# A change to a kernel

A Trainium2 kernel in raw Bass. Each change is traced through the code before it is run; then its result is given, and at the end why.

## The inputs

From the reference program:

~~~python
D_MODEL = 1024
BATCH = 1
SEQ = 256
DEPTH = 1
DEC_BATCH = 8
DEC_SEQ = 16
PAST_LEN = 256
CHUNK = 64
META = 16
HEAD_DIM = 64
MIX_WIDTH = D_MODEL
FOX_WIDTH = MIX_WIDTH // 2
FOX_HEADS = FOX_WIDTH // HEAD_DIM
DIFF_WIDTH = MIX_WIDTH - FOX_WIDTH
DIFF_HEADS = DIFF_WIDTH // (2 * HEAD_DIM)
N_IN = 3 * FOX_WIDTH + FOX_HEADS + 3 * DIFF_WIDTH
SPLITS = [int(i) for i in np.cumsum([FOX_WIDTH, FOX_WIDTH, FOX_WIDTH, FOX_HEADS, DIFF_WIDTH, DIFF_WIDTH, DIFF_WIDTH])[:-1]]
ROPE_THETA = 10000.0
Q_BLOCK = 128
N_EXPERTS = 32
TOP_K = 4
D_FF = D_MODEL
SWIGLU_LIMIT = 7.0
SWIGLU_ALPHA = 1.702
MOE_BLOCK = 128
RMS_EPS = 1e-6
FORGET_BIAS_INIT = 3.0
GAIN_NOISE = 0.01
LAMBDA_STD = 0.1
ROUTER_BIAS_STD = 0.01
BIAS_STD = 0.01
kernel_name = 'fox_diff_hybrid_stream_step'
F32 = jnp.float32
_drawn_inputs = setup_inputs
def setup_inputs(seed: int = 0) -> dict:
    key = jax.random.key(seed)
    ks = iter(jax.random.split(key, 32))
    def normal(shape, scale=1.0):
        return scale * jax.random.normal(next(ks), shape, F32)
    def gain(shape):
        return 1.0 + GAIN_NOISE * normal(shape)
    return {
        'x_prompt': normal((BATCH, SEQ, D_MODEL)),
        'x_sample': normal((DEC_BATCH, DEC_SEQ, D_MODEL)),
        'cache_fox_k': normal((DEPTH, DEC_BATCH, PAST_LEN, FOX_HEADS, HEAD_DIM)),
        'cache_fox_v': normal((DEPTH, DEC_BATCH, PAST_LEN, FOX_HEADS, HEAD_DIM)),
        'cache_fox_logf': jax.nn.log_sigmoid(FORGET_BIAS_INIT + normal((DEPTH, DEC_BATCH, PAST_LEN, FOX_HEADS))),
        'cache_diff_k': normal((DEPTH, DEC_BATCH, PAST_LEN, DIFF_HEADS, 2 * HEAD_DIM)),
        'cache_diff_v': normal((DEPTH, DEC_BATCH, PAST_LEN, DIFF_HEADS, 2 * HEAD_DIM)),
        'meta_tokens': normal((META, D_MODEL)),
        'attn_norm': gain((DEPTH, D_MODEL)),
        'w_in': normal((DEPTH, D_MODEL, N_IN), D_MODEL ** -0.5),
        'b_forget': FORGET_BIAS_INIT + normal((DEPTH, FOX_HEADS), 0.1),
        'fox_q_norm': gain((DEPTH, HEAD_DIM)),
        'fox_k_norm': gain((DEPTH, HEAD_DIM)),
        'diff_q_norm': gain((DEPTH, HEAD_DIM)),
        'diff_k_norm': gain((DEPTH, HEAD_DIM)),
        'lambda_q1': normal((DEPTH, HEAD_DIM), LAMBDA_STD),
        'lambda_k1': normal((DEPTH, HEAD_DIM), LAMBDA_STD),
        'lambda_q2': normal((DEPTH, HEAD_DIM), LAMBDA_STD),
        'lambda_k2': normal((DEPTH, HEAD_DIM), LAMBDA_STD),
        'diff_out_norm': gain((DEPTH, 2 * HEAD_DIM)),
        'w_out': normal((DEPTH, MIX_WIDTH, D_MODEL), MIX_WIDTH ** -0.5),
        'ffn_norm': gain((DEPTH, D_MODEL)),
        'w_router': normal((DEPTH, D_MODEL, N_EXPERTS), D_MODEL ** -0.5),
        'b_router': normal((DEPTH, N_EXPERTS), ROUTER_BIAS_STD),
        'w_gate_up': normal((DEPTH, N_EXPERTS, D_MODEL, 2 * D_FF), D_MODEL ** -0.5),
        'b_gate_up': normal((DEPTH, N_EXPERTS, 2 * D_FF), BIAS_STD),
        'w_down': normal((DEPTH, N_EXPERTS, D_FF, D_MODEL), D_FF ** -0.5),
        'b_down': normal((DEPTH, N_EXPERTS, D_MODEL), BIAS_STD),
    }
def setup_inputs(seed=0):
    import zlib
    import numpy as np
    out = dict(_drawn_inputs(seed))
    spreads = {}
    factors = {'fox_q_norm': 8.0,
     'fox_k_norm': 5.135,
     'diff_k_norm': 3.351,
     'b_gate_up': 8.0,
     'b_down': 8.0}
    for name, (base, spread) in spreads.items():
        noise = np.random.default_rng([zlib.crc32(name.encode()), seed]).standard_normal(out[name].shape)
        drawn = base * np.exp(spread * noise) if base else spread * noise
        out[name] = __import__('jax').numpy.asarray(drawn.astype(out[name].dtype))
    for name, factor in factors.items():
        out[name] = (out[name] * factor).astype(out[name].dtype)
    return out
~~~

## The kernel

This version passes the check below. Parts that the changes do not touch are left out, as marked.

~~~python
import concourse.bass as bass
from concourse import mybir
from contextlib import ExitStack
F32 = mybir.dt.float32
I32 = mybir.dt.int32
U32 = mybir.dt.uint32
ACT = mybir.ActivationFunctionType
ALU = mybir.AluOpType
AX = mybir.AxisListType
D = 1024
META, SEQ, BATCH_D, NEW, PAST = 16, 256, 8, 16, 256
HD = 64
FOX_H, DIFF_H = 8, 4
W = 512
E, TOPK, FF = 32, 4, 1024
P = 128
KC = D // P
EPS = 1e-6
LAM_INIT = 0.8 - 0.6
NEG = -1.0e30
TILES = [(0, META), (META, P), (META + P, P), (META + 2 * P, P)]
NTOK = META + SEQ + P
NKEY_P = META + SEQ
NKEY_S = META + PAST + NEW
SLOTS = 64
PAIRS = E // 2
CHUNKS_OVER = 3 * P // SLOTS - 1
PIECES = 12
RING = 8
SLOT_W = 2048
PIECE_W = 4096
LEAD = 2
Y_BASE = 6
CONSTS = [("ident", 128), ("eye4", 32), ("smask", 16), ("ones", 128), ("iota", 64), ("own", 128), ("maps", 2),
          ("cumul", 130), ("cumul_s", 288), ("offs", 8), ("causal", 128), ("chunk", 128)]
def constants():
# ... lines 37 to 40 left out
    c["eye4"] = np.tile(np.eye(E), (4, 1))
# ... lines 42 to 44 left out
    before = ((i[:, None] < i[None, :]) * 1.0).astype(np.float32)
    c["ones"] = np.ones((P, P))
    c["iota"] = np.tile(np.arange(64.0), (P, 1))
# ... lines 48 to 56 left out
    c["offs"] = np.tile(np.arange(8.0) * SLOTS, (P, 1))
# ... lines 58 to 69 left out
def build(nc, io, out):
    ctx = ExitStack()
    with ctx:
        arena_t = ctx.enter_context(nc.sbuf_tensor("arena", [P, 53200], F32))
        arena = arena_t[:, :]
        psum = ctx.enter_context(nc.psum_tensor("psum", [P, 8 * 512], F32))
        banks = [psum[:, 512 * i:512 * (i + 1)] for i in range(8)]
        def sem(name):
            return ctx.enter_context(nc.semaphore(name))
        def at(off, n):
            return arena[:, off:off + n]
        def at3(off, a, b):
            return at(off, a * b).rearrange("p (a b) -> p a b", a=a)
        def slot(s, n=1):
            return at(s * SLOT_W, n * SLOT_W)
        def piece_slot(s):
            return at(s * PIECE_W, PIECE_W)
        base = RING * PIECE_W
        C = {}
# ... lines 89 to 94 left out
        def take(n):
            nonlocal cur
            cur += n
            return cur - n
# ... lines 99 to 109 left out
        stat = at(take(48), 48)
# ... lines 111 to 119 left out
        V = at(a0 + 7296, 2048).rearrange("p (t g n) -> p t g n", t=2, g=2)
# ... lines 121 to 133 left out
        rot = at(t0 + 3584, 256).rearrange("p (t c h) -> p t c h", t=4, c=2)
        ss8 = at3(t0 + 3840, 2, 8)
        vecs = at(a0 + 2048, 128)
        junk = at(t0, 1024)
# ... lines 138 to 144 left out
        XT = [at3(a0 + 6144 + 1024 * i, 8, P) for i in range(2)]
# ... lines 146 to 158 left out
        RK = at3(lf0, 3, E)
        GT = at3(lf0 + 96, 3, E)
        M = at3(lf0 + 192, 3, E)
# ... lines 162 to 164 left out
        OVI = at(hn0 + 2370, 164).bitcast(I32)
        IDX = at(hn0 + 2536, 8).bitcast(U32)
        own_e = [at(hn0 + 2544 + 128 * i, P) for i in range(2)]
        before = at(hn0 + 2800, P)
# ... lines 169 to 172 left out
        ident = C["ident"]
        s_const, s_rot, s_small, s_wff = sem("s_const"), sem("s_rot"), sem("s_small"), sem("s_wff")
        s_gx = sem("s_gx")
        s_vec, o_turned, o_copied, h_done = sem("s_vec"), sem("o_turned"), sem("o_copied"), sem("h_done")
        actT_done, actT_a, actT_v, down_done, rows_a, rows_v = [sem(n) for n in
            ("actT_done", "actT_a", "actT_v", "down_done", "rows_a", "rows_v")]
        s_x = [sem(f"s_x{t}") for t in range(4)]
        s_win = [sem(f"s_win{b}") for b in range(6)]
        s_wout = sem("s_wout")
        ring_in = [sem(f"ring_in{i}") for i in range(RING)]
        s_ck, s_cv = [sem("s_ck0"), sem("s_ck1")], [sem("s_cv0"), sem("s_cv1")]
        s_v3 = [sem("s_v3_0"), sem("s_v3_1")]
        s_lfc, s_lfn, s_lfout = sem("s_lfc"), sem("s_lfn"), sem("s_lfout")
        s_store = [sem("s_store0"), sem("s_store1")]
        s_vout = sem("s_vout")
        s_xr, s_wrt, s_bdn, s_bgu = sem("s_xr"), sem("s_wrt"), sem("s_bdn"), sem("s_bgu")
        s_bef, bs_ready = sem("s_bef"), sem("bs_ready")
        gates_ready, selg_ready, h_rc = sem("gates_ready"), sem("selg_ready"), sem("h_rc")
        cum_done, ncs_ready, lfT_done = sem("cum_done"), sem("ncs_ready"), sem("lfT_done")
        s_yout = sem("s_yout")
        v_step, a_step, g_step = sem("v_step"), sem("a_step"), sem("g_step")
        sq_done, ms_done, rt_done, xn_done = sem("sq_done"), sem("ms_done"), sem("rt_done"), sem("xn_done")
        vec_T, gcol_done, xT_done, hnT_a, hnT_v = sem("vec_T"), sem("gcol_done"), sem("xT_done"), sem("hnT_a"), sem("hnT_v")
        z_done, z_sq, z_ms, z_rt, z_read, z_out, z_copied = [sem(n) for n in
            ("z_done", "z_sq", "z_ms", "z_rt", "z_read", "z_out", "z_copied")]
        z_scaled, z_T, zT_copied, ff_done = sem("z_scaled"), sem("z_T"), sem("zT_copied"), sem("ff_done")
        gain_ready, zero_ready, meta_v = sem("gain_ready"), sem("zero_ready"), sem("meta_v")
        lg_v, lg_a, lf_ready, lam_v, lam_a, comb_ready = [sem(n) for n in
            ("lg_v", "lg_a", "lf_ready", "lam_v", "lam_a", "comb_ready")]
        kc_T, kc_v, kc_a, kc_g = sem("kc_T"), sem("kc_v"), sem("kc_a"), sem("kc_g")
        scored, maxed, exped, normed, turned, turn_copied, mixed, mix_copied = [sem(n) for n in
            ("scored", "maxed", "exped", "normed", "turned", "turn_copied", "mixed", "mix_copied")]
        d_sq, d_sum, d_ms, d_rt, d_done = sem("d_sq"), sem("d_sum"), sem("d_ms"), sem("d_rt"), sem("d_done")
        o_done, y_added, h_sq, h_ms, h_rt, h_n = [sem(n) for n in ("o_done", "y_added", "h_sq", "h_ms", "h_rt", "h_n")]
        h_T, hT_a, hT_v, logit_done, top_done, gate_done, route_done = [sem(n) for n in
            ("h_T", "hT_a", "hT_v", "logit_done", "top_done", "gate_done", "route_done")]
        rank_done, table_done = sem("rank_done"), sem("table_done")
        sel_ready, selT_done, selT_copied, xg_done, xg_a, xg_v, piece_done = [sem(n) for n in
            ("sel_ready", "selT_done", "selT_copied", "xg_done", "xg_a", "xg_v", "piece_done")]
        glu_ready, sig_ready, act_ready, scat_done = [sem(n) for n in
            ("glu_ready", "sig_ready", "act_ready", "scat_done")]
        e_step, p_step = sem("e_step"), sem("p_step")
        BLOCKS = [(512, "k", 0), (1024, "v", 0), (2056, "k", 1), (0, "q", 0), (1544, "q", 1), (2568, "v", 1)]
        META_BLOCKS = [0, 1, 2, 5]
        units = [(bi, kind, g, t) for bi, (_, kind, g) in enumerate(BLOCKS[:5]) for t in (1, 2, 3)]
        meta0 = len(units)
        units += [(bi, *BLOCKS[bi][1:], 0) for bi in META_BLOCKS]
        units += [(5, *BLOCKS[5][1:], t) for t in (1, 2, 3)]
        NU = len(units)
        def upto(pred, n):
            return sum(1 for x in units[:n] if pred(x))
        def rows_of(u):
            bi, _, _, t = units[u]
            b = 32 * META_BLOCKS.index(bi) if t == 0 else 0
            return slice(b, b + META) if t == 0 else slice(0, P)
        def wide_before(u):
            return [i for i in range(u) if units[i][3] != 0]
        def z_bank(u):
            return banks[7] if units[u][3] == 0 else banks[4 + len(wide_before(u)) % 2]
        def is_n(x):
            return x[1] != "v"
        def is_o(x):
            return x[1] != "v" or x[3] in (0, 3)
        def is_st(x):
            return is_o(x) and x[1] != "q"
        def free_zo(eng, u, o):
            before = o_before(u, o % 2)
            if before:
                i = before[-1]
                if is_n(units[i]):
                    eng.wait_ge(z_T, upto(is_n, i + 1))
                elif units[i][3] == 0:
                    eng.wait_ge(meta_v, 2 * (units[i][2] + 1))
                if stores_on(u, o % 2):
                    eng.wait_ge(s_store[o % 2], 16 * stores_on(u, o % 2))
        def last_of(bi):
            return max(i for i, x in enumerate(units) if x[0] == bi) + 1
        def o_before(u, parity):
            return [i for i in range(u) if is_o(units[i]) and upto(is_o, i) % 2 == parity]
        def stores_on(u, parity):
            return sum(1 for i in o_before(u, parity) if is_st(units[i]))
# ... lines 254 to 264 left out
        NA = len(att)
# ... lines 266 to 268 left out
        NT = len(turns)
        def turns_upto(i):
            return sum(1 for x in turns if x <= i)
        def key_tiles(x):
            if x["where"] == "p":
                return [(META + P * j, P, j) for j in range(x["qt"] + 1)] + [(0, META, 2)]
            return [(0, P, 0), (P, P, 1), (PAST, META + NEW, 2)]
        def piece_src(pair, r):
            e = pair * 2 + r % 2
            name, i = ("w_gate_up", r // 2) if r < 8 else ("w_down", (r - 8) // 2)
            rows_ = io[name][0, bass.ds(e, 1)].rearrange("a (p q) n -> p (a q n)", p=P)
            return rows_[:, PIECE_W * i:PIECE_W * (i + 1)]
        def over_slot(r):
            s = (r + LEAD) % RING
            return s, len([x for x in range(PIECES) if (x + LEAD) % RING == s]), r // RING
        block = ctx.enter_context(nc.Block())
        def run_pairs(eng, body):
            with eng.Fori(0, PAIRS // 2 - 1) as it:
                for u in range(2):
                    body(it, u, lambda k, c, u=u: it * (2 * k) + (u * k + c),
                         lambda k, c, u=u: it * (2 * k) + ((u + 1) * k + c))
            it = PAIRS // 2 - 1
            for u in range(2):
                body(it, u, lambda k, c, u=u: (2 * it + u) * k + c,
                     (lambda k, c, u=u: (2 * it + u + 1) * k + c) if u == 0 else None)
# ... lines 294 to 307 left out
        def _(sp):
# ... lines 309 to 316 left out
            def load_w_in(bi):
                c0 = BLOCKS[bi][0]
                sp.dma_start(slot(2 * bi, 2).rearrange("p (k n) -> p k n", k=8),
                             io["w_in"][0, :, c0:c0 + W].rearrange("(k p) n -> p k n", p=P)).then_inc(s_win[bi], 16)
# ... lines 321 to 326 left out
            for i, name in enumerate(("lambda_q1", "lambda_k1", "lambda_q2", "lambda_k2")):
                sp.dma_start(lamv[:, i], io[name][0].partition_broadcast(P)).then_inc(s_small, 16)
            sp.dma_start(rot.rearrange("p t c h -> p (t c h)"), io["rot"][:, :]).then_inc(s_rot, 16)
            sp.dma_start(b_rt, io["b_router"][0].partition_broadcast(P)).then_inc(s_small, 16)
            for bi in range(1, 6):
# ... lines 332 to 335 left out
            def load_cache(b, kv):
                i = b % 2
                for g, name in enumerate(("cache_fox_", "cache_diff_")):
                    sp.dma_start(cache[i][:, 2 * g + "kv".index(kv)],
                                 io[name + kv][0, b].rearrange("(t p) h d -> p t (h d)", p=P)
                                 ).then_inc((s_ck if kv == "k" else s_cv)[i], 16)
            def load_v3(b):
                for g, name in enumerate(("fox_v_s", "diff_v_s")):
                    sp.dma_start(v3[b % 2][META:META + NEW, g], out[name][0, b].rearrange("i h d -> i (h d)")
                                 ).then_inc(s_v3[b % 2], 16)
            load_cache(0, "k")
            load_cache(0, "v")
            for u, (bi, kind, g, t) in enumerate(units):
                r0, n = TILES[t]
                name = ("fox_", "diff_")[g] + kind
                if kind != "q":
                    dst = (out[name + "_p"][0, 0, r0:r0 + n].rearrange("r h d -> r (h d)") if t < 3 else
                           out[name + "_s"][0].rearrange("b i h d -> (b i) (h d)"))
                if kind == "k":
                    sp.wait_ge(z_out, upto(is_n, u + 1))
                    sp.dma_start(dst, zo[upto(is_o, u) % 2][rows_of(u)]).then_inc(s_store[upto(is_o, u) % 2], 16)
                elif kind == "v":
                    sp.wait_ge(z_copied, u + 1 - upto(is_n, u + 1))
                    src = V[:, t - 1, g] if t in (1, 2) else zo[upto(is_o, u) % 2][rows_of(u)]
                    which = s_vout if t in (1, 2) else s_store[upto(is_o, u) % 2]
                    sp.dma_start(dst, src).then_inc(which, 16)
                if u == 0:
# ... lines 363 to 413 left out
            def refill(it, j):
                q = (j + RING) % (2 * PIECES)
                sp.wait_ge(piece_done, it * (2 * PIECES) + (j + 1))
                pair = it * 2 + (2 if j + RING >= 2 * PIECES else 0) + q // PIECES
                s = (q + LEAD) % RING
                sp.dma_start(piece_slot(s), piece_src(pair, q % PIECES)).then_inc(ring_in[s], 16)
# ... lines 420 to 431 left out
                sp.dma_start(out["y_sample"].rearrange("b i n -> (b i) n")[:, cols], y[:, 2, cols]).then_inc(s_yout, 16)
            sp.wait_ge(s_yout, 64)
            sp.wait_ge(piece_done, PIECES * PAIRS)
            def over(p, r, at_):
                sp.wait_ge(piece_done, at_(PIECES, 0))
                for q in range(PIECES):
                    s, _, use = over_slot(q)
                    if use:
                        sp.wait_ge(piece_done, at_(PIECES, q - RING + 1))
                    sp.dma_start(piece_slot(s), piece_src(p, q)).then_inc(ring_in[s], 16)
                sp.wait_ge(y_added, at_(6, Y_BASE + 6))
                for t in range(2):
                    sp.dma_start(out["y_prompt"][0, P * t:P * (t + 1), :], y[:, t]).then_inc(s_yout, 16)
                sp.dma_start(out["y_sample"].rearrange("b i n -> (b i) n"), y[:, 2]).then_inc(s_yout, 16)
            over_blocks(sp, over)
        @block.gpsimd
        def _(g_):
            steps = [0]
            def link(ins):
                steps[0] += 1
                ins.then_inc(g_step, 1)
                g_.wait_ge(g_step, steps[0])
            for g in range(2):
                nc.gpsimd.memset(at(a0 + 5248 + 1024 * g, 1024), 0.0).then_inc(zero_ready, 1)
            g_.wait_ge(s_rot, 16)
            for u, (bi, kind, g, t) in enumerate(units):
                if kind == "v" or g == 0:
                    continue
                n = TILES[t][1]
                o = upto(is_o, u)
                rw = rows_of(u)
                zv = zg[rw].rearrange("p (h c d) -> p h c d", h=8, c=2)
                ov = zo[o % 2][rw].rearrange("p (h c d) -> p h c d", h=8, c=2)
                bv = rb[rw].rearrange("p (h c d) -> p h c d", h=8, c=2)
                cos = rot[rw, t, 0:1, :].unsqueeze(1).to_broadcast([n, 8, 2, 32])
                sin = rot[rw, t, 1:2, :].to_broadcast([n, 8, 32])
                g_.wait_ge(z_scaled, upto(is_n, u + 1))
                free_zo(g_, u, o)
                nc.gpsimd.tensor_tensor(ov, zv, cos, ALU.mult)
                nc.gpsimd.tensor_tensor(bv[:, :, 0], zv[:, :, 1], sin, ALU.mult)
                link(nc.gpsimd.tensor_tensor(bv[:, :, 1], zv[:, :, 0], sin, ALU.mult))
                nc.gpsimd.tensor_tensor(ov[:, :, 0], ov[:, :, 0], bv[:, :, 0], ALU.subtract)
                nc.gpsimd.tensor_tensor(ov[:, :, 1], ov[:, :, 1], bv[:, :, 1], ALU.add).then_inc(z_out, 1)
            g_.wait_ge(zT_copied, upto(is_n, NU))
            g_.wait_ge(s_store[1], 16 * stores_on(NU, 1))
            for s in range(2 * BATCH_D):
                b, g = s // 2, s % 2
                if s < 2:
                    nc.gpsimd.tensor_copy(kTc[g][:, :, PAST:PAST + META], kT[g][:, :, 0:META])
                else:
                    g_.wait_ge(scored, s_unit[s - 2] + 1)
                nc.gpsimd.tensor_copy(kTc[g][:, :, META + PAST:], kT[g][:, :, NKEY_P + NEW * b:NKEY_P + NEW * (b + 1)]
                                      ).then_inc(kc_g, 1)
                if g == 0:
                    if b == 0:
                        g_.wait_ge(maxed, 2 * FOX_H)
                    else:
                        g_.wait_ge(scored, s_unit[s - 2] + 1)
                    nc.gpsimd.tensor_copy(bs[0:64].rearrange("p (h i) -> p h i", h=8),
                                          ident[0:64, 8 * b:8 * b + 8].unsqueeze(2).to_broadcast([64, 8, NEW])
                                          ).then_inc(bs_ready, 1)
            def build_sel(u, pair, at_, r=None):
                n0 = [0]
                def lk(ins):
                    n0[0] += 1
                    ins.then_inc(p_step, 1)
                    g_.wait_ge(p_step, at_(n0[0]))
                    nc.gpsimd.tensor_tensor(stat[:, 42:43], stat[:, 43:44], stat[:, 43:44], ALU.add)
                lk(nc.gpsimd.tensor_copy(pRK[u], RK[:, :, bass.ds(pair * 2, 2)]))
                if r is not None:
                    lk(nc.gpsimd.tensor_copy(pO, C["offs"][:, bass.ds(r + 1, 1)]))
                    lk(nc.gpsimd.tensor_scalar(pRK[u], pRK[u], pO, None, ALU.subtract))
                for t in range(3):
                    for x in range(2):
                        cols = slice(SLOTS * x, SLOTS * (x + 1))
                        last = nc.gpsimd.tensor_scalar(sel[u][:, t, cols], C["iota"], pRK[u][:, t, x:x + 1], None, ALU.is_equal)
                last.then_inc(sel_ready, 1)
                nc.gpsimd.tensor_copy(own_e[u].rearrange("p (x s) -> p x s", x=2),
                                      C["eye4"][:, bass.ds(pair * 2, 2)].unsqueeze(2).to_broadcast([P, 2, SLOTS]))
                g_.wait_ge(gates_ready, 1)
                lk(nc.gpsimd.tensor_copy(pG[u], GT[:, :, bass.ds(pair * 2, 2)]))
                for t in range(3):
                    for x in range(2):
                        cols = slice(SLOTS * x, SLOTS * (x + 1))
                        last = nc.gpsimd.tensor_scalar(selg[u][:, t, cols], C["iota"], pRK[u][:, t, x:x + 1],
                                                       pG[u][:, t, x:x + 1], ALU.is_equal, ALU.mult)
                last.then_inc(selg_ready, 1)
            g_.wait_ge(table_done, 1)
            for u in range(2):
                build_sel(u, u, lambda c, u=u: 2 * u + c)
            with g_.Fori(0, PAIRS // 2 - 1) as it:
                for u in range(2):
                    g_.wait_ge(piece_done, it * (2 * PIECES) + (u * PIECES + 9))
                    build_sel(u, it * 2 + (u + 2), lambda c, u=u: it * 4 + (4 + 2 * u + c))
            def over(p, r, at_):
                g_.wait_ge(piece_done, at_(PIECES, 0))
                build_sel(0, p, lambda c: at_(4, c - 32), r)
            g_.wait_ge(gate_done, 4)
            over_blocks(g_, over)
        @block.scalar
        def _(ac):
            steps = [0]
            def link(ins):
                steps[0] += 1
                ins.then_inc(a_step, 1)
                ac.wait_ge(a_step, steps[0])
            ac.wait_ge(gain_ready, 1)
            for t in range(4):
                n = TILES[t][1]
# ... lines 541 to 543 left out
            ac.wait_ge(ms_done, 1)
            nc.scalar.activation(stat[:, 4:8], stat[:, 0:4], ACT.Sqrt).then_inc(rt_done, 1)
            ac.wait_ge(vec_T, 1)
            nc.scalar.activation(gcol[:, 0:17], banks[0][:, 480:497], ACT.Copy).then_inc(gcol_done, 1)
# ... lines 548 to 560 left out
            def zT_evac(u):
                bi, kind, g, t = units[u]
                r0, n = TILES[t]
                m = upto(is_n, u)
                bank = banks[2 + m % 2][:, :].rearrange("p (j r) -> p j r", j=4)
                ac.wait_ge(z_T, m + 1)
                if kind == "k":
                    nc.scalar.activation(kT[g][:, :, r0:r0 + n], bank[:, :, 0:n], ACT.Copy).then_inc(zT_copied, 1)
                elif t < 3:
                    nc.scalar.activation(qT[g][:, :, P * (t - 1):P * t], bank, ACT.Copy).then_inc(zT_copied, 1)
                else:
                    for i in range(2):
                        half = slice(64 * i, 64 * i + 64)
                        last = nc.scalar.activation(qS[g][half, :, :, 16 * i:16 * i + 16],
                                                    bank[half].rearrange("p j (b i) -> p j b i", b=8), ACT.Copy)
                    last.then_inc(zT_copied, 1)
            ac.wait_ge(zero_ready, 2)
            late = []
            for u, (bi, kind, g, t) in enumerate(units):
                n = TILES[t][1]
                rw = rows_of(u)
                z = z_bank(u)[rw, :]
                m = upto(is_n, u)
                ac.wait_ge(z_done, u + 1)
                if kind != "v":
                    if m >= 1:
                        ac.wait_ge(z_ms, m)
                    if m == 0:
                        ac.wait_ge(hnT_v, 4)
                    nc.scalar.activation(sq[rw], z, ACT.Square).then_inc(z_sq, 1)
                    ac.wait_ge(z_ms, m + 1)
                    nc.scalar.activation(ss8[rw, 1], ss8[rw, 0], ACT.Sqrt).then_inc(z_rt, 1)
                    late.append(u)
                else:
                    if t in (1, 2):
                        dst = V[:, t - 1, g]
                    else:
                        o = upto(is_o, u)
                        free_zo(ac, u, o)
                        dst = zo[o % 2][rw]
                    nc.scalar.activation(dst, z, ACT.Copy).then_inc(z_copied, 1)
                    if t == 0:
                        for i in range(2):
                            nc.scalar.activation(v3[i][0:META, g], z, ACT.Copy).then_inc(meta_v, 1)
                while late and late[0] <= u - 2:
                    zT_evac(late.pop(0))
            while late:
                zT_evac(late.pop(0))
            def kc_evac(s):
                ac.wait_ge(kc_T, 2 * s + 2)
                if s >= 2:
                    ac.wait_ge(scored, s_unit[s - 2] + 1)
                nc.scalar.activation(kTc[s % 2][:, :, P:2 * P],
                                     banks[5][:, :].rearrange("p (j r) -> p j r", j=4), ACT.Copy).then_inc(kc_a, 1)
            def exps(i):
                x = att[i]
                ac.wait_ge(maxed, i + 1)
                if i >= 3:
                    ac.wait_ge(normed, i - 1)
                    if turns_upto(i - 3):
                        ac.wait_ge(turned, turns_upto(i - 3))
                nc.scalar.activation(probs[i % 3][:, 0:x["nk"]], banks[i % 2][:, 0:x["nk"]], ACT.Exp,
                                     bias=stat[:, 12 + i % 3:13 + i % 3],
                                     accum_out=stat[:, 16 + i % 3:17 + i % 3]).then_inc(exped, 1)
            def turn_evac(i):
                x, e = att[i], turn_no[i]
                ac.wait_ge(turned, e + 1)
                if e >= 2:
                    ac.wait_ge(mixed, e - 1)
                tiles = key_tiles(x)
                w = P
                bank = banks[2 + e % 2][:, 0:384].rearrange("p (j r) -> p j r", j=3)
                nf = len(tiles) - 1
                nr = tiles[-1][1]
                nc.scalar.activation(pT[e % 2][:, 0:nf, 0:w], bank[:, 0:nf, 0:w], ACT.Copy)
                nc.scalar.activation(pT[e % 2][0:nr, 2, 0:w], bank[0:nr, 2, 0:w], ACT.Copy).then_inc(turn_copied, 1)
            assert upto(is_o, NU) % 2 == 0
            ac.wait_ge(s_store[0], 16 * stores_on(NU, 0))
            for i in range(-3, NA + 2):
# ... lines 640 to 650 left out
                if 0 <= h < DIFF_H:
                    ac.wait_ge(d_ms, h + 1)
                    nc.scalar.activation(dsq[:, h], dsq[:, h], ACT.Sqrt).then_inc(d_rt, 1)
            ac.wait_ge(mix_copied, NT)
            nc.scalar.activation(dsq_s.rearrange("p (h r) -> p h r", h=4), oT[:, 4:8, SEQ:], ACT.Square).then_inc(d_sq, 1)
            ac.wait_ge(d_ms, DIFF_H + 1)
            nc.scalar.activation(dsq_s, dsq_s, ACT.Sqrt).then_inc(d_rt, 1)
            def square(t):
                ac.wait_ge(y_added, 2 * t + 2)
                link(nc.scalar.activation(junk2, y[:, t], ACT.Square, accum_out=stat[:, 20 + t:21 + t]))
                nc.scalar.activation(stat[:, 40:41], stat[:, 20:21], ACT.Copy).then_inc(h_sq, 1)
            def root(t):
                ac.wait_ge(h_ms, t + 1)
                nc.scalar.activation(stat[:, 24 + t:25 + t], stat[:, 20 + t:21 + t], ACT.Sqrt).then_inc(h_rt, 1)
            def scale(t):
                ac.wait_ge(h_rc, t + 1)
                nc.scalar.activation(x2n[:, t].rearrange("s (k p) -> s p k", k=8), y[:, t].rearrange("s (p k) -> s p k", k=8),
                                     ACT.Copy, scale=stat[:, 24 + t:25 + t]).then_inc(h_n, 1)
            def hT_evac(t):
                ac.wait_ge(h_T, t + 1)
                if t == 2:
                    ac.wait_ge(logit_done, 1)
                for k in range(4):
                    last = nc.scalar.activation(XTr[t][:, k], banks[0][:, P * k:P * (k + 1)], ACT.Copy,
                                                scale=gcol[:, 8 + k:9 + k])
                last.then_inc(hT_a, 1)
            def gates(t):
                ac.wait_ge(top_done, t + 1)
                nc.scalar.activation(rt[:, 64 + 16 * t:68 + 16 * t], rt[:, 16 * t:16 * t + 4], ACT.Exp,
                                     bias=stat[:, 28 + t:29 + t], accum_out=stat[:, 32 + t:33 + t]).then_inc(gate_done, 1)
# ... lines 681 to 695 left out
            def gathered(at_, u):
                ac.wait_ge(xg_done, at_(2, 1))
                for k in range(4):
                    last = nc.scalar.activation(XT[u][:, k], banks[6][:, P * k:P * (k + 1)], ACT.Copy,
                                                scale=gcol_x[:, k:k + 1])
                last.then_inc(xg_a, 1)
            def pair(at_, u, next_at=None):
                for n in range(4):
                    ac.wait_ge(glu_ready, at_(4, n + 1))
                    nc.scalar.activation(sg[n % 2], tg[n % 2], ACT.Sigmoid, scale=1.702).then_inc(sig_ready, 1)
                if next_at:
                    gathered(next_at, 1 - u)
                ac.wait_ge(actT_done, at_(2, 1))
                nc.scalar.activation(actT[:, 0:4], banks[4].rearrange("p (c s) -> p c s", c=4), ACT.Copy).then_inc(actT_a, 1)
                ac.wait_ge(selT_done, at_(1, 1))
                nc.scalar.activation(gT, banks[3][:, 0:384], ACT.Copy).then_inc(selT_copied, 1)
                ac.wait_ge(down_done, at_(1, 1))
                nc.scalar.activation(rows[:, 0:512], banks[0], ACT.Copy).then_inc(rows_a, 1)
# ... lines 714 to 716 left out
            def over(p, r, at_):
                gathered(at_, 0)
                pair(at_, 0)
                ac.wait_ge(s_yout, at_(48, 64 + 48 - 48 * PAIRS))
                nc.scalar.activation(stat[:, 40:41], stat[:, 20:21], ACT.Copy)
            over_blocks(ac, over)
        @block.vector
        def _(ve):
            steps = [0]
            def link(ins):
                steps[0] += 1
                ins.then_inc(v_step, 1)
                ve.wait_ge(v_step, steps[0])
            link(nc.vector.memset(stat, 1.0))
            nc.vector.tensor_copy(stat[:, 9:10], stat[:, 8:9]).then_inc(gain_ready, 1)
            ve.wait_ge(sq_done, 1)
            nc.vector.tensor_scalar(stat[:, 0:4], stat[:, 0:4], 1.0 / D, EPS, ALU.mult, ALU.add).then_inc(ms_done, 1)
            ve.wait_ge(rt_done, 1)
            link(nc.vector.reciprocal(stat[:, 0:4], stat[:, 4:8]))
            for t in range(4):
                n = TILES[t][1]
# ... lines 738 to 759 left out
            nc.vector.tensor_tensor_scan(nc_p[0:8], a[:, 0:NKEY_P], a[:, 0:NKEY_P], 0.0, ALU.add, ALU.bypass
                                         ).then_inc(lf_ready, 1)
            for i in range(2):
                link(nc.vector.tensor_tensor(lamv[:, 2 * i], lamv[:, 2 * i], lamv[:, 2 * i + 1], ALU.mult))
                link(nc.vector.tensor_reduce(stat[:, 10 + i:11 + i], lamv[:, 2 * i], AX.X, ALU.add))
            nc.vector.tensor_copy(stat[:, 9:10], stat[:, 8:9]).then_inc(lam_v, 1)
            ve.wait_ge(lam_a, 1)
            link(nc.vector.tensor_tensor(stat[:, 11:12], stat[:, 11:12], stat[:, 10:11], ALU.subtract))
            link(nc.vector.tensor_scalar(stat[:, 11:12], stat[:, 11:12], -LAM_INIT, None, ALU.add))
            link(nc.vector.tensor_scalar(gcol[:, 16:17], gcol[:, 16:17], 1.0 - LAM_INIT, None, ALU.mult))
            link(nc.vector.scalar_tensor_tensor(out=C["maps"][:, 0:1], in0=C["maps"][:, 1:2], scalar=stat[:, 11:12],
                                                in1=C["maps"][:, 0:1], op0=ALU.mult, op1=ALU.add))
            nc.vector.tensor_scalar(comb, comb, C["maps"][:, 0:1], None, ALU.mult).then_inc(comb_ready, 1)
            for u, (bi, kind, g, t) in enumerate(units):
                if kind == "v":
                    continue
                n = TILES[t][1]
                m = upto(is_n, u)
                rw = rows_of(u)
                z = z_bank(u)[rw, :].rearrange("p (h d) -> p h d", h=8)
                ve.wait_ge(z_sq, m + 1)
                link(nc.vector.tensor_reduce(ss8[rw, 0], sq[rw].rearrange("p (h d) -> p h d", h=8), AX.X, ALU.add))
                nc.vector.tensor_scalar(ss8[rw, 0], ss8[rw, 0], 1.0 / HD, EPS, ALU.mult, ALU.add).then_inc(z_ms, 1)
                ve.wait_ge(z_rt, m + 1)
                link(nc.vector.reciprocal(ss8[rw, 1], ss8[rw, 1]))
                ins = nc.vector.tensor_tensor(zn[rw].rearrange("p (h d) -> p h d", h=8), z,
                                              ss8[rw, 1].unsqueeze(2).to_broadcast([n, 8, HD]), ALU.mult)
                ins.then_inc(z_read, 1)
                ve.wait_ge(z_read, m + 1)
                gi = 2 * g + (kind == "k")
                if m and units[[i for i in range(u) if is_n(units[i])][-1]][2] == 1:
                    ve.wait_ge(z_out, m)
                if g == 0:
                    o = upto(is_o, u)
                    free_zo(ve, u, o)
                    dst = zo[o % 2]
                else:
                    dst = zg
                ins = nc.vector.tensor_tensor(dst[rw].rearrange("p (h d) -> p h d", h=8),
                                              zn[rw].rearrange("p (h d) -> p h d", h=8),
                                              gains[rw, gi:gi + 1].to_broadcast([n, 8, HD]), ALU.mult)
                if g == 0:
                    ins.then_inc(z_out, 1)
                    ve.wait_ge(z_out, m + 1)
                    nc.vector.tensor_copy(stat[:, 9:10], stat[:, 8:9]).then_inc(z_scaled, 1)
                else:
                    ins.then_inc(z_scaled, 1)
                    ve.wait_ge(z_scaled, m + 1)
                if m == 1:
# ... lines 809 to 813 left out
                    ve.wait_ge(lf_ready, 2)
                    nc.vector.tensor_copy(lf_new[0:META], lf[0:META, 0:1].to_broadcast([META, 8, 8])).then_inc(lf_ready, 1)
            def kc_evac(s):
                ve.wait_ge(kc_T, 2 * s + 1)
                if s >= 2:
                    ve.wait_ge(scored, s_unit[s - 2] + 1)
                nc.vector.tensor_copy(kTc[s % 2][:, :, 0:P],
                                      banks[4][:, :].rearrange("p (j r) -> p j r", j=4)).then_inc(kc_v, 1)
            def maxes(i):
                x = att[i]
                S = banks[i % 2]
# ... lines 825 to 835 left out
            def norms(i):
# ... lines 837 to 839 left out
                ve.wait_ge(exped, i + 1)
                link(nc.vector.reciprocal(r, r))
                if x.get("m") == 1:
                    link(nc.vector.tensor_tensor(r, r, stat[:, 11:12], ALU.mult))
# ... lines 844 to 849 left out
            def mix_evac(i):
                x, e = att[i], turn_no[i]
                O = banks[6 + e % 2]
# ... lines 853 to 866 left out
            def o_evac(i):
                x, e = att[i], turn_no[i]
                ve.wait_ge(o_turned, x["s"] + 1)
                cols = slice(SEQ + NEW * x["b"], SEQ + NEW * (x["b"] + 1))
                Ov = banks[6 + e % 2][:, 256:384].rearrange("p (j i q) -> p j i q", j=4, i=2)
                if x["g"] == 0:
                    for i2 in range(2):
                        half = slice(64 * i2, 64 * i2 + 64)
                        ins = nc.vector.tensor_copy(oT[half, 0:4, cols], Ov[half, :, i2, :])
                else:
                    ins = nc.vector.tensor_copy(oT[:, 4:8, cols], Ov[:, :, 0, :])
                ins.then_inc(mix_copied, 1)
            for i in range(-3, NA + 2):
# ... lines 880 to 897 left out
                if 1 <= h <= DIFF_H:
                    ve.wait_ge(d_rt, h)
                    link(nc.vector.reciprocal(dsq[:, h - 1], dsq[:, h - 1]))
                    nc.vector.scalar_tensor_tensor(out=oT[:, 3 + h, 0:SEQ], in0=oT[:, 3 + h, 0:SEQ],
                                                   scalar=gcol[:, 16:17], in1=dsq[:, h - 1],
                                                   op0=ALU.mult, op1=ALU.mult).then_inc(d_done, 1)
            def residual(n):
                t, hf = n // 2, n % 2
                ve.wait_ge(o_done, n + 1)
                cols = slice(512 * hf, 512 * hf + 512)
                nc.vector.tensor_tensor(y[:, t, cols], banks[4 + n % 2], y[:, t, cols], ALU.add).then_inc(y_added, 1)
# ... lines 909 to 913 left out
            ve.wait_ge(d_rt, DIFF_H + 1)
            link(nc.vector.reciprocal(dsq_s, dsq_s))
            nc.vector.scalar_tensor_tensor(out=oT[:, 4:8, SEQ:], in0=oT[:, 4:8, SEQ:], scalar=gcol[:, 16:17],
                                           in1=dsq_s.rearrange("p (h r) -> p h r", h=4), op0=ALU.mult, op1=ALU.mult
                                           ).then_inc(d_done, 1)
            def mean(t):
                ve.wait_ge(h_sq, t + 1)
                nc.vector.tensor_scalar(stat[:, 20 + t:21 + t], stat[:, 20 + t:21 + t], 1.0 / D, EPS, ALU.mult, ALU.add
                                        ).then_inc(h_ms, 1)
            def hT_evac(t):
                ve.wait_ge(h_T, t + 1)
                if t == 2:
                    ve.wait_ge(logit_done, 1)
                for k in range(4):
                    last = nc.vector.tensor_scalar(XTr[t][:, 4 + k], banks[1][:, P * k:P * (k + 1)],
                                                   gcol[:, 12 + k:13 + k], None, ALU.mult)
                last.then_inc(hT_v, 1)
            def invert(t):
                ve.wait_ge(h_rt, t + 1)
                nc.vector.reciprocal(stat[:, 24 + t:25 + t], stat[:, 24 + t:25 + t]).then_inc(h_rc, 1)
                ve.wait_ge(h_rc, t + 1)
            def route(t):
                L = rt[:, 128 + 32 * t:160 + 32 * t]
# ... lines 937 to 994 left out
            def further_blocks():
                for r in range(CHUNKS_OVER):
                    link(nc.vector.tensor_scalar(ovf[0:1, 16 * r:16 * r + 16], ovm[0:1], float(SLOTS * (r + 1)), None,
                                                 ALU.is_gt))
                link(nc.vector.tensor_tensor_scan(ovo[0:1, 0:80], ovf[0:1], ovf[0:1], 0.0, ALU.add, ALU.bypass))
                link(nc.vector.tensor_copy(OVI[0:1, 160:161], ovo[0:1, 79:80]))
                link(nc.vector.tensor_tensor(ovo[0:1, 0:80], ovo[0:1, 0:80], ovf[0:1], ALU.subtract))
                link(nc.vector.tensor_copy(OVI[0:1, 0:80], ovf[0:1]))
                nc.vector.tensor_copy(OVI[0:1, 80:160], ovo[0:1, 0:80]).then_inc(gate_done, 1)
            def gathered(at_, u):
                ve.wait_ge(xg_done, at_(2, 2))
                for k in range(4):
                    last = nc.vector.tensor_scalar(XT[u][:, 4 + k], banks[7][:, P * k:P * (k + 1)],
                                                   gcol_x[:, 4 + k:5 + k], None, ALU.mult)
                last.then_inc(xg_v, 1)
            def pair(at_, u, next_at=None):
                K = 8
                n0 = [0]
                def lk(ins):
                    n0[0] += 1
                    ins.then_inc(e_step, 1)
                    ve.wait_ge(e_step, at_(K, n0[0]))
                def product(n):
                    ve.wait_ge(sig_ready, at_(4, n + 1))
                    nc.vector.tensor_tensor(act_rows[:, 32 * n:32 * (n + 1)],
                                            ta[n % 2].rearrange("s (p q) -> s p q", q=8),
                                            sg[n % 2].rearrange("s (p q) -> s p q", q=8), ALU.mult
                                            ).then_inc(act_ready, 1)
                for n in range(4):
# ... lines 1024 to 1027 left out
                    H = banks[n]
# ... lines 1029 to 1051 left out
            def over(p, r, at_):
                gathered(at_, 0)
                ve.wait_ge(s_yout, at_(48, 64 - 48 * PAIRS))
                pair(at_, 0)
            over_blocks(ve, over)
        @block.tensor
        def _(pe):
# ... lines 1059 to 1076 left out
            def turn_z(u):
                bi, kind, g, t = units[u]
                n = TILES[t][1]
                m = upto(is_n, u)
                pe.wait_ge(z_out, m + 1)
                if m >= 2:
                    pe.wait_ge(zT_copied, m - 1)
                for j in range(4):
                    last = nc.tensor.transpose(banks[2 + m % 2][:, P * j:P * j + n],
                                               zo[upto(is_o, u) % 2][rows_of(u), P * j:P * (j + 1)],
                                               ident[rows_of(u), rows_of(u)])
                last.then_inc(z_T, 1)
            late = []
            for u, (bi, kind, g, t) in enumerate(units):
# ... lines 1091 to 1100 left out
                elif t != 0:
# ... lines 1102 to 1104 left out
                    if len(wide) >= 2:
                        i = wide[-2]
                        if is_n(units[i]):
                            pe.wait_ge(z_read, upto(is_n, i + 1))
                        else:
                            pe.wait_ge(z_copied, i + 1 - upto(is_n, i + 1))
                    wv = slot(2 * bi, 2).rearrange("p (k n) -> p k n", k=8)
                    for k in range(8):
# ... lines 1113 to 1125 left out
            while late:
                turn_z(late.pop(0))
            pe.wait_ge(zT_copied, upto(is_n, NU))
            pe.wait_ge(lf_ready, 3)
            pe.wait_ge(comb_ready, 1)
# ... lines 1131 to 1147 left out
            def scores(i):
                x = att[i]
                S = banks[i % 2]
# ... lines 1151 to 1192 left out
            def mix(i):
# ... lines 1194 to 1199 left out
                if x["where"] == "p":
# ... lines 1201 to 1203 left out
                    if e == 2 * FOX_H:
                        pe.wait_ge(z_copied, NU - upto(is_n, NU))
                    dst = O[64 * (h % 2):64 * (h % 2) + 64, 0:P] if g == 0 else O[:, 0:P]
                    vc = slice(HD * h, HD * h + HD) if g == 0 else slice(2 * HD * h, 2 * HD * (h + 1))
# ... lines 1208 to 1221 left out
            def turn_out(i):
                x, e = att[i], turn_no[i]
                pe.wait_ge(o_copied, x["s"] + 1)
                nc.tensor.transpose(banks[6 + e % 2][:, 256:384], o_rows, ident).then_inc(o_turned, 1)
            def cum_cached():
                pe.wait_ge(z_copied, NU - upto(is_n, NU))
                pe.wait_ge(s_lfc, 32)
                pe.wait_ge(s_lfn, 16)
                R = banks[4][0:64]
# ... lines 1231 to 1241 left out
            def project_out(n):
                t, hf = n // 2, n % 2
                if n >= 2:
                    pe.wait_ge(y_added, n - 1)
                for k in range(8):
                    wv = slot(k // 2).rearrange("p (k n) -> p k n", k=2)
                    last = mm(banks[4 + n % 2], oT[:, k, P * t:P * (t + 1)], wv[:, k % 2, 512 * hf:512 * hf + 512],
                              start=(k == 0), stop=(k == 7))
                last.then_inc(o_done, 1)
# ... lines 1251 to 1274 left out
            def turn_rows(t):
                pe.wait_ge(y_added, 2 * t + 2)
                if t >= 1:
                    pe.wait_ge(hT_a, t)
                    pe.wait_ge(hT_v, t)
                for k in range(8):
                    last = nc.tensor.transpose(banks[k // 4][:, P * (k % 4):P * (k % 4 + 1)],
                                               y[:, t, P * k:P * (k + 1)], ident)
                last.then_inc(h_T, 1)
            def logits(t):
                pe.wait_ge(hT_a, t + 1)
                pe.wait_ge(hT_v, t + 1)
                pe.wait_ge(s_wrt, 16)
                for k in range(8):
                    last = mm(banks[(2, 6, 7)[t]][:, 0:32], XTr[t][:, k], w_rt[:, k], start=(k == 0), stop=(k == 7))
                last.then_inc(logit_done, 1)
# ... lines 1291 to 1304 left out
            R = banks[3]
# ... lines 1306 to 1316 left out
            def gather(at_, u):
                pe.wait_ge(sel_ready, at_(1, 1))
                for k in range(8):
                    for t in range(3):
                        last = mm(banks[6 + k // 4][:, P * (k % 4):P * (k % 4 + 1)], x2n[:, t, P * k:P * (k + 1)],
                                  sel[u][:, t], start=(t == 0), stop=(t == 2))
                    if k % 4 == 3:
                        last.then_inc(xg_done, 1)
# ... lines 1325 to 1387 left out
            def main(it, u, at_, nx):
                def arrived(r):
                    q = PIECES * u + r
                    s = (q + LEAD) % RING
                    pe.wait_ge(ring_in[s], it * (16 * 3) + 16 * (q // RING + 1))
                    return s
                pair(at_, u, arrived, nx)
# ... lines 1395 to 1397 left out
            def over(p, r_, at_):
                def arrived(r):
                    s, uses, use = over_slot(r)
                    before_ = 16 * PAIRS * PIECES // RING
                    pe.wait_ge(ring_in[s], at_(16 * uses, before_ + 16 * (use + 1) - PAIRS * 16 * uses))
                    return s
                pe.wait_ge(y_added, at_(6, Y_BASE))
                gather(at_, 0)
                pair(at_, 0, arrived)
            pe.wait_ge(gate_done, 4)
            over_blocks(pe, over)
_INS = ["x_prompt", "x_sample", "cache_fox_k", "cache_fox_v", "cache_fox_logf", "cache_diff_k", "cache_diff_v",
# ... lines 1410 to 1412 left out
_OUTS = [("y_prompt", (1, 256, 1024)), ("y_sample", (8, 16, 1024)),
# ... lines 1414 to 1417 left out
def kernel(**inputs):
# ... lines 1419 to 1423 left out
    consts, rot, before = constants()
    for name, a in [(n, inputs[n]) for n in _INS] + [("consts", consts), ("rot", rot), ("before", before)]:
        a = np.ascontiguousarray(a)
        arrays[f"in_{name}"] = a
        io[name] = nc.dram_tensor(f"in_{name}", a.shape, mybir.dt.from_np(a.dtype), kind="ExternalInput").ap()
    for name, shape in _OUTS:
        out[name] = nc.dram_tensor(f"out_{name}", shape, F32, kind="ExternalOutput").ap()
# ... lines 1431 to 1434 left out
~~~

## The check

Each version is built for the chip and then run in the instruction-level simulator with its race detector on. The run must end, and the outputs must be finite and agree with the reference within bounds. A version can fail by a data race, a semaphore race, a deadlock, NaN or inf, wrong values, a read of memory that it has not written, or a refusal by the build. The simulator fills memory that was never written with NaN and refuses most reads of bytes that still belong to an earlier tile.

## Change 1, to the kernel above

~~~diff
--- before.py
+++ after.py
@@ -196,6 +196,7 @@
         z_done, z_sq, z_ms, z_rt, z_read, z_out, z_copied = [sem(n) for n in
             ("z_done", "z_sq", "z_ms", "z_rt", "z_read", "z_out", "z_copied")]
         z_scaled, z_T, zT_copied, ff_done = sem("z_scaled"), sem("z_T"), sem("zT_copied"), sem("ff_done")
+        half_ready = sem("half_ready")
         gain_ready, zero_ready, meta_v = sem("gain_ready"), sem("zero_ready"), sem("meta_v")
         lg_v, lg_a, lf_ready, lam_v, lam_a, comb_ready = [sem(n) for n in
             ("lg_v", "lg_a", "lf_ready", "lam_v", "lam_a", "comb_ready")]
@@ -453,13 +454,20 @@
                 g_.wait_ge(g_step, steps[0])
             for g in range(2):
                 nc.gpsimd.memset(at(a0 + 5248 + 1024 * g, 1024), 0.0).then_inc(zero_ready, 1)
-            g_.wait_ge(s_rot, 16)
+            nc.gpsimd.memset(stat[:, 44:45], -0.5).then_inc(half_ready, 1)
+            g_.wait_ge(half_ready, 1)
             for u, (bi, kind, g, t) in enumerate(units):
-                if kind == "v" or g == 0:
+                if kind == "v":
                     continue
                 n = TILES[t][1]
+                rw = rows_of(u)
+                g_.wait_ge(z_ms, upto(is_n, u) + 1)
+                nc.gpsimd.tensor_tensor(ss8[rw, 1], ss8[rw, 0], stat[rw, 44:45].to_broadcast([n, 8]), ALU.pow
+                                        ).then_inc(z_rt, 1)
+                if g == 0:
+                    continue
+                g_.wait_ge(s_rot, 16)
                 o = upto(is_o, u)
-                rw = rows_of(u)
                 zv = zg[rw].rearrange("p (h c d) -> p h c d", h=8, c=2)
                 ov = zo[o % 2][rw].rearrange("p (h c d) -> p h c d", h=8, c=2)
                 bv = rb[rw].rearrange("p (h c d) -> p h c d", h=8, c=2)
@@ -588,8 +596,6 @@
                     if m == 0:
                         ac.wait_ge(hnT_v, 4)
                     nc.scalar.activation(sq[rw], z, ACT.Square).then_inc(z_sq, 1)
-                    ac.wait_ge(z_ms, m + 1)
-                    nc.scalar.activation(ss8[rw, 1], ss8[rw, 0], ACT.Sqrt).then_inc(z_rt, 1)
                     late.append(u)
                 else:
                     if t in (1, 2):
@@ -781,7 +787,6 @@
                 link(nc.vector.tensor_reduce(ss8[rw, 0], sq[rw].rearrange("p (h d) -> p h d", h=8), AX.X, ALU.add))
                 nc.vector.tensor_scalar(ss8[rw, 0], ss8[rw, 0], 1.0 / HD, EPS, ALU.mult, ALU.add).then_inc(z_ms, 1)
                 ve.wait_ge(z_rt, m + 1)
-                link(nc.vector.reciprocal(ss8[rw, 1], ss8[rw, 1]))
                 ins = nc.vector.tensor_tensor(zn[rw].rearrange("p (h d) -> p h d", h=8), z,
                                               ss8[rw, 1].unsqueeze(2).to_broadcast([n, 8, HD]), ALU.mult)
                 ins.then_inc(z_read, 1)
~~~

### Trace

1. The diff, hunk by hunk.
   - Hunk 1 adds the semaphore `half_ready`.
   - Hunk 2, on gpsimd, adds a memset of `stat[:, 44:45]` to -0.5 with its own wait. It drops the early `s_rot` wait to a later place, visits g == 0 units too, waits on `z_ms`, and writes `ss8[rw, 1]` as `ss8[rw, 0] ** stat[rw, 44]`, incrementing `z_rt`. `rw` moves up.
   - Hunk 3 removes from scalar the wait on `z_ms` at m+1 and the `Sqrt` that incremented `z_rt`.
   - Hunk 4 removes the vector reciprocal of `ss8[rw, 1]`, a linked instruction on `v_step`.

2. Hunk 1. The printed names in the semaphore section come to roughly 140, against the 256 on the core, of which some are reserved, so one more likely fits. `half_ready` has one increment, by the gpsimd memset, and one waiter at 1, gpsimd itself. No name collision is visible.

3. Hunk 2, the new constant. Who else writes column 44 of `stat`? `stat = at(take(48), 48)` covers columns 0 to 47. The vector body begins:
   - `link(nc.vector.memset(stat, 1.0))`, which writes all 48 columns on all 128 partitions, column 44 included;
   - then `nc.vector.tensor_copy(stat[:, 9:10], stat[:, 8:9]).then_inc(gain_ready, 1)`.

   The gpsimd body is printed whole at its start. It issues two zero memsets at `a0 + 5248` and `a0 + 6272`, each incrementing `zero_ready`, then `memset(stat[:, 44:45], -0.5)`. No wait precedes any of the three. In particular gpsimd never waits on `gain_ready`, which is the signal that the vector memset has landed; scalar does, with `ac.wait_ge(gain_ready, 1)`, before it uses `stat`.

4. Is there any edge in the other direction, making vector wait for gpsimd first? The vector memset is the first instruction of its body, with only the `link` definition ahead of it, so nothing from gpsimd can hold it back. `g_.wait_ge(half_ready, 1)` orders gpsimd only with itself. The two writes to `stat[:, 44:45]` are therefore unordered both ways. They come from two engines, which the skill's overview describes as independent instruction streams that synchronise only through semaphores.

5. Do later waits repair this? Before the first power, gpsimd waits `z_ms` at 1. Vector increments `z_ms` long after its linked memset, so the read of column 44 is ordered after both writes. That orders reader against writers, not the writers against each other. If the vector memset lands last, column 44 holds 1.0, the power becomes `x ** 1`, and the normalisation multiplies by the mean square instead of its inverse root. If gpsimd lands last the value is -0.5. The two 1024-column memsets queued ahead on gpsimd make the favourable outcome likely in time, since the vector memset covers only 48 columns, but duration is no ordering. A race detector sees two overlapping writes with no path between them.

6. Hunk 2, the power's operands. `ss8[rw, 0]` is [n, 8] in SBUF, the broadcast is [n, 8], and the output is [n, 8], all float32 and on the same partitions from `rows_of(u)`. PSUM is not touched, so gpsimd may access all three. The Trainium skill does not say whether gpsimd's `tensor_tensor` takes `ALU.pow`; the printed lines leave that open, and nothing printed refuses it. For x = mean + 1e-6 > 0, `x ** -0.5` equals the reciprocal of the square root, so values would agree.

7. Counts for `z_rt`. For u = 0, `upto(is_n, 0)` is 0, so gpsimd waits `z_ms` at 1 and `z_rt` becomes 1; vector waits `z_rt` at m+1 = 1. Units 3 to 5 are "v" and are skipped. For u = 6, m = 3: gpsimd waits 4 and `z_rt` becomes 4. The last normed units are the meta ones at g = 0 and g = 1. Block 5 is "v". So each non-"v" unit has exactly one increment, as the removed `Sqrt` gave.

8. Does gpsimd's new serial order deadlock? For g == 0 it does the power and continues. For g == 1 it does the power, then waits `s_rot`, `z_scaled` at m+1, and `free_zo`. Vector reaches `z_scaled` after `z_rt` at m+1, which the power has already supplied. Vector then holds the next unit on `z_out` at m if the previous normed unit had g == 1, and gpsimd raises that before moving on. `free_zo` depends on `z_T`, which tensor raises from earlier `z_out` values, and on stores of earlier units. No cycle appears. `s_rot` is raised by a load on sync that has no visible dependence on gpsimd.

9. Write-after-read on `ss8`. The power for m+1 waits `z_ms` at m+2. Vector issues that only after `ve.wait_ge(z_read, m + 1)`, so its multiply has finished reading `ss8[rw, 1]` and the power for m has finished reading `ss8[rw, 0]`, since that multiply waited on `z_rt`. Closed by those two waits.

10. Hunk 3. With the scalar wait on `z_ms` at m+1 gone, the next Square into `sq` still waits `ac.wait_ge(z_ms, m)`, whose m is the next unit's index, so the vector reduction has read `sq` first. At m = 0 `hnT_v` at 4 still stands. For "v" units the copy waits `z_done` and, where it writes `zo`, `free_zo`. The z bank is released to tensor by `z_read`, which follows `z_sq`, so Square has read it.

11. Hunk 4. The removed reciprocal was the only transform between `z_rt` and the multiply. `link` counts in Python, so `v_step` values close up consistently. The multiply still sits behind `z_rt` at m+1, now the gpsimd completion.

12. Weighing. The step 3 fault is present on every schedule as a missing edge and occurs at the very start, before any value is used. A wrong value from `x ** 1` is only possible on one landing order and would be met later. The forecast is a data race on `stat[:, 44:45]` between the vector memset of `stat` and the gpsimd memset to -0.5. The remaining uncertainty is legality of the power operator on gpsimd, which would be met at build.

Verdict before the run: it fails with a data race (chance of passing: 5 in 100).

### Result

The version failed with a data race.

~~~text
RaceCondition: Single-core race (core 0)
WRITE(arena) without proper synchronization with prior op WRITE(arena) which is DVE instruction #1, but this WRITE is only synchronized with DVE instructions through #0.
Prior Instruction I-1909 : DVE Memset out=[dt.float32@arena_set+34298:[[53200, 128], [1, 48]]] mode=Const constant=1065353216  update:S[v_step]++1
Current Instruction I-641 :  PL Memset out=[dt.float32@arena_set+34342:[[53200, 128], [1, 1]]] mode=Const constant=3204448256  update:S[half_ready]++1
~~~

## Trying a fix

Step 3 found this fault. Arena column 34298 with 48 columns is Vector's `memset(stat, 1.0)`, its instruction #1; 34342 = 34298 + 44 is gpsimd's -0.5 write, synchronized only through #0. The write needs a wait on `gain_ready`, which follows the linked memset.

~~~diff
--- before.py
+++ after.py
@@ -455,4 +455,5 @@
             for g in range(2):
                 nc.gpsimd.memset(at(a0 + 5248 + 1024 * g, 1024), 0.0).then_inc(zero_ready, 1)
+            g_.wait_ge(gain_ready, 1)
             nc.gpsimd.memset(stat[:, 44:45], -0.5).then_inc(half_ready, 1)
             g_.wait_ge(half_ready, 1)
~~~

Vector raises `gain_ready` only after waiting for its linked memset, so the -0.5 write now follows the 1.0 write and survives. That increment waits for nothing from gpsimd, and the zero memsets still run first, so no cycle arises. The counts of `z_ms` and `z_rt` stay one per normed unit. The remaining risks are a refusal of `ALU.pow` on gpsimd and a use of column 44 in a left-out line. Chance of passing: 80 in 100.

The patched version passed the check.

The run confirms that waiting on `gain_ready` ends the race and that the simulator and build take `ALU.pow` on gpsimd; the patched version was not run on a chip. The patch cures the fault and keeps the whole change. It gives up only the freedom of the one-column memset to overlap Vector's opening. No printed line shows a second place to mend. What left-out lines do with column 44 stays unread.

## Why change 1 failed

The rule, which the code and the message bear out, is that two writes to the same bytes from two engines need a semaphore path between them; a later reader that waits for both does not supply one. Before the change, the printed gpsimd lines first touched `stat` in `build_sel`, behind `g_.wait_ge(table_done, 1)`. A chip is exposed too: the Trainium skill's overview of the architecture calls unsynced concurrent access to the same memory a real hazard.

The trace in hindsight. Steps 3 and 4 decided it, and they hold. Step 5's guess that gpsimd probably lands last was not tested on a chip. The open doubt of step 6, whether gpsimd takes `ALU.pow` in `tensor_tensor`, is settled for the build and simulator, since the patched version keeps that instruction; it is not settled for a chip. The pass of the patched version also agrees with steps 7 to 9, which found no deadlock or `ss8` race in the new order.

To carry over. When a change puts a new constant into a spare column of a shared buffer from another engine, find every write from a different engine that covers that column, start-up memsets included, and check that a semaphore path orders it against the new write, so that the constant stands when it is read.
